# A change to a kernel

A Trainium2 kernel in Tile. Each change is traced through the code before it is run; then its result is given, and at the end why.

## The inputs

From the reference program:

~~~python
D_MODEL = 1024
BATCH = 1
SEQ = 128
DEPTH = 2
DEC_BATCH = 1
DEC_SEQ = 256
PAST_LEN = 128
GRID_W = 64
EPS = 1e-6
NEG_INF = -1e30
ROPE_BASE = 10000.0
BLOCK = 128
WINDOW = 128
HEAD_DIM = 64
RET_HEADS = 4
RET_WIDTH = RET_HEADS * HEAD_DIM
HY_WIDTH = 256
HY_ORDER = 2
HY_BANDS = 8
HY_POS_DIM = 1 + 2 * HY_BANDS
HY_FILTER_HIDDEN = 64
HY_DECAY_SLOW = 3.07
HY_DECAY_FAST = 15.35
GQA_Q_HEADS = 4
GQA_KV_HEADS = 2
GQA_GROUPS = GQA_Q_HEADS // GQA_KV_HEADS
MLA_HEADS = 4
MLA_Q_RANK = 256
MLA_KV_RANK = 128
MLA_NOPE = 64
MLA_ROPE = 32
MLA_V = 64
D_FF = 2816
RET_IN = 4 * RET_WIDTH
HY_IN = (HY_ORDER + 1) * HY_WIDTH
GQA_IN = (GQA_Q_HEADS + 2 * GQA_KV_HEADS) * HEAD_DIM
MLA_IN = MLA_Q_RANK + MLA_KV_RANK + MLA_ROPE
IN_WIDTH = RET_IN + HY_IN + GQA_IN + MLA_IN
MIX_WIDTH = RET_WIDTH + HY_WIDTH + GQA_Q_HEADS * HEAD_DIM + MLA_HEADS * MLA_V
kernel_name = 'hybrid_flow_trunk_ctx_prefix_step'
_first_inputs = setup_inputs
_narrow_inputs = setup_inputs
~~~

The reference program's inputs, by name, type and shape:

~~~text
x_prompt: float32 [1, 128, 1024]
x_sample: float32 [1, 256, 1024]
state_ret: float32 [1, 2, 2, 4, 64, 64]
cache_gqa_k: float32 [1, 2, 2, 128, 64]
cache_gqa_v: float32 [1, 2, 2, 128, 64]
cache_mla_ckv: float32 [1, 2, 128, 128]
cache_mla_krope: float32 [1, 2, 128, 32]
c: float32 [1, 1024]
c_ctx: float32 [1024]
ada_w: float32 [2, 1024, 6144]
ada_b: float32 [2, 6144]
norm_g: float32 [2, 4, 1024]
w_in: float32 [2, 1024, 2720]
ret_decay_logit: float32 [2, 2, 4]
ret_gn_g: float32 [2, 256]
hy_short_w: float32 [2, 3, 768]
hy_short_b: float32 [2, 768]
hy_w1: float32 [2, 17, 64]
hy_b1: float32 [2, 64]
hy_w2: float32 [2, 64, 64]
hy_b2: float32 [2, 64]
hy_w3: float32 [2, 64, 1024]
hy_decay: float32 [2, 2, 256]
hy_bias: float32 [2, 2, 256]
gqa_sink: float32 [2, 4]
mla_q_norm: float32 [2, 256]
mla_kv_norm: float32 [2, 128]
mla_w_uq: float32 [2, 256, 384]
mla_w_uk: float32 [2, 128, 256]
mla_w_uv: float32 [2, 128, 256]
w_out: float32 [2, 1024, 1024]
ffn_w_up: float32 [2, 1024, 5632]
ffn_conv_w: float32 [2, 3, 2816]
ffn_conv_b: float32 [2, 2816]
ffn_w_down: float32 [2, 2816, 1024]
~~~

## The kernel

This version passes the check below. Parts that the changes do not touch are left out, as marked.

~~~python
from contextlib import ExitStack, nullcontext
import numpy as np
import concourse.bass as bass
import concourse.tile as tile
from concourse import mybir
from concourse._compat import with_exitstack
F32 = mybir.dt.float32
F32R = mybir.dt.float32r
BF16 = mybir.dt.bfloat16
I32 = mybir.dt.int32
ACTF = mybir.ActivationFunctionType
ALU = mybir.AluOpType
# ... lines 13 to 18 left out
TP = 386
C0 = [0, 130, 258]
# ... lines 21 to 37 left out
ha2 lv2 ia2 W0 u1 U0 hold la2  G0 G1 U1
# ... lines 39 to 41 left out
n1 za0 xa1 xb1 mb2 hv0 sa1 c1 sb1 R1 P1 N1 qa2 iv0 b2 qb2 zv1 tv1 ya2 yb2 r2 W0 za1 p2 ta0 n2 W1 xb2 ha0 sb2
# ... lines 43 to 48 left out
iv0 yb2 n2 xa2 xb2 lv0 ha1 sa2 sb2 c2 R2 A2 hv1 ia1 P2 iv1 N2 la1 k0 zv2 za2 tv2 ta2 ha2 hv2 iv2 ia2 L3 A3 lv1
 k1 W0 lv2 la2 k2 as
# ... lines 51 to 69 left out
def _consts():
# ... lines 71 to 81 left out
    mt = np.zeros((128, 256))
    mt[64:96] = np.concatenate([cos, cos], 1).T
    mt[96:128] = np.concatenate([-sin, sin], 1).T
    c["mrope"] = mt
# ... lines 86 to 95 left out
    c["is"] = np.sin(a).T.reshape(2, 128, 128).transpose(1, 0, 2).reshape(128, 256)
# ... lines 97 to 131 left out
def _cat(d):
    off, o = {}, 0
    for k, v in d.items():
        off[k] = (o, v.shape[1])
        o += v.shape[1]
    return np.ascontiguousarray(np.concatenate([np.asarray(v, np.float32) for v in d.values()], 1)), off
def _pad(a):
    o = np.zeros((128, a.shape[1]), np.float32)
    o[:a.shape[0]] = a
# ... lines 141 to 143 left out
def _units_fm(w, cols):
    t = w[:, cols]
    n = t.shape[1] // 128
    return t.reshape(8, 128, n, 128).transpose(2, 1, 0, 3).reshape(n, 128, 1024)
def _units_tm(w, cols):
    t = w[:, cols]
    return t.reshape(8, 128, t.shape[1]).transpose(1, 0, 2)
def _layout(i):
    A = {}
# ... lines 153 to 170 left out
    ret, hy, gq, ml = 0, 1024, 1792, 2304
    r = np.arange
    gcol = gq + np.concatenate([r(0, 64), r(128, 192), r(64, 128), r(192, 256), r(256, 384)])
    fmc = np.concatenate([gcol, hy + r(768), ret + r(0, 512), ret + r(768, 1024)])
    ca = np.concatenate([ret + r(512, 768), gq + r(384, 512), ml + r(384, 416)])
# ... lines 176 to 182 left out
    lp, lm = [], []
    for l in range(DEPTH):
# ... lines 185 to 191 left out
        d["sink"] = np.broadcast_to(i["gqa_sink"][l][None], (128, 4))
        a, poff = _cat(d)
        lp.append(a)
# ... lines 195 to 200 left out
        d["wuq"] = wq.transpose(1, 0, 2, 3).reshape(128, 1024)
        d["wuk"] = i["mla_w_uk"][l]
        d["wuv"] = i["mla_w_uv"][l]
        a, moff = _cat(d)
        lm.append(a)
    A["lp"], A["lm"] = np.stack(lp), np.stack(lm)
# ... lines 207 to 223 left out
    A = {k: np.ascontiguousarray(v) for k, v in A.items()}
    return A, (coff0, coff, foff, poff, moff)
# ... lines 226 to 234 left out
def trunk(ctx: ExitStack, tc: tile.TileContext, A, O, offs, depth=DEPTH):
    nc = tc.nc
    coff0, coff, foff, poff, moff = offs
    V, S, G, T = nc.vector, nc.scalar, nc.gpsimd, nc.tensor
    per = ctx.enter_context(tc.tile_pool(name="per", reuse_waits="tile", bufs=1))
# ... lines 240 to 243 left out
    sm = ctx.enter_context(tc.tile_pool(name="sm", reuse_waits="tile", bufs=4))
    pa = ctx.enter_context(tc.tile_pool(name="pa", bufs=2, space=PSUM))
    pm = ctx.enter_context(tc.tile_pool(name="pm", bufs=5, space=PSUM))
    cst0 = per.tile([128, A["cst0"].shape[1]], F32, name="cst0")
    cst = per.tile([128, A["cst"].shape[1]], F32, name="cst")
    def cc(name, a=0, b=None):
        t, (o, w) = (cst0, coff0[name]) if name in coff0 else (cst, coff[name])
        return t[:, o + a:o + (w if b is None else b)]
# ... lines 252 to 281 left out
        S.activation(out=th0, in_=cT, func=ACTF.Tanh, scale=0.5)
        V.scalar_tensor_tensor(out=th0, in0=th0, scalar=1.0, in1=cT, op0=ALU.add, op1=ALU.mult)
# ... lines 284 to 288 left out
        S.activation(out=y, in_=ss, func=ACTF.Sqrt, scale=1.0 / d, bias=col(14))
        V.tensor_scalar(b, ss, -0.5 / d, -0.5 * EPS, ALU.mult, ALU.add)
        V.reciprocal(y, y)
        V.tensor_tensor(out=u, in0=y, in1=y, op=ALU.mult)
        V.tensor_tensor(out=u, in0=u, in1=b, op=ALU.mult)
        V.scalar_tensor_tensor(out=y, in0=u, scalar=1.5, in1=y, op0=ALU.add, op1=ALU.mult)
# ... lines 295 to 297 left out
        S.activation(out=y, in_=after, func=ACTF.Sqrt, scale=0.0, bias=col(14))
# ... lines 299 to 304 left out
    def split(src, hi, lo, eng=None):
        S.copy(hi, src)
        (eng or V).tensor_tensor(out=lo, in0=src, in1=hi, op=ALU.subtract)
# ... lines 308 to 311 left out
    def wparts(n=1024, pool=None, bufs=4):
        kw = {"bufs": bufs} if pool is not None else {}
        return [(pool or wh).tile([128, 1024], F32R, tag=g, name="w" + g, **kw)[:, 0:n] for g in ("hi", "lo")]
    def wsplit(raw, hi, lo, h, eng=None):
        n = raw.shape[1] // 2
        sl = slice(h * n, h * n + n)
        split(raw[:, sl], hi[:, sl], lo[:, sl], eng)
    def wunit(src, n=1024, pool=None, bufs=4, eng=None):
        raw = wraw(src, n)
        hi, lo = wparts(n, pool, bufs)
        for h in range(2):
            wsplit(raw, hi, lo, h, eng)
        return hi, lo
# ... lines 325 to 328 left out
    class Ada:
# ... lines 330 to 332 left out
        def load(self, k):
            rows = self.raws[k] = []
            for c in range(2):
                pool, tag = {"r": (wr, "raw"), "h": (wh, "hi"), "l": (wh, "lo")}[self.places[2 * k + c]]
                raw = pool.tile([128, 1024], F32, tag=tag, name="araw")
                nc.sync.dma_start(out=raw, in_=A["ada"][self.l, 2 * self.g + c, k])
                rows.append(raw)
# ... lines 340 to 359 left out
        def end(self):
            if self.sb is not None:
# ... lines 362 to 370 left out
            elif src is not sb:
                V.tensor_copy(sb[:, 0:256], src[:, 0:256])
                S.copy(sb[:, 256:512], src[:, 256:512])
# ... lines 374 to 447 left out
    def load_lp(l):
        t = lpp.tile([128, A["lp"].shape[2]], F32, tag="lp", name="lp")
        nc.sync.dma_start(out=t, in_=A["lp"][l])
        def get(name, a=0, b=None):
            o, w = poff[name]
            return t[:, o + a:o + (w if b is None else b)]
        return t, get
    def lp_tables(t, get):
        fh = lpp.tile([128, NF, 4], F32, tag="ffh", name="ffh")
        V.tensor_scalar(fh.rearrange("p f t -> p (f t)"), get("ffc"), 0.5, None, ALU.mult)
        lg = get("lg")
        W = lg.shape[1]
# ... lines 460 to 464 left out
        S.activation(out=e, in_=lg, func=ACTF.Abs)
        S.activation(out=e, in_=e, func=ACTF.Exp, scale=-1.0)
        V.tensor_scalar(s, e, 2.0, None, ALU.add)
        V.reciprocal(s, s)
        V.tensor_tensor(out=s, in0=e, in1=s, op=ALU.mult)
        V.tensor_tensor(out=s2, in0=s, in1=s, op=ALU.mult)
# ... lines 471 to 474 left out
        V.tensor_tensor(out=pol, in0=pol, in1=s, op=ALU.mult)
        V.scalar_tensor_tensor(out=lgt, in0=lg, scalar=0.0, in1=pol, op0=ALU.min, op1=ALU.subtract)
        return get, fh, lgt
# ... lines 478 to 488 left out
        kd = per.tile([128, 4, 2], F32, tag="kd", name="kd")
        S.activation(out=kd[:, :, 0], in_=lgt[:, 0:4], func=ACTF.Exp, scale=col(12))
        S.activation(out=kd[:, :, 1], in_=lgt[:, 4:8], func=ACTF.Exp, scale=col(13))
        return tab, kd, lgt
    def filter_steps(fp, st, sps):
        fz = fp.tile([18, 640], F32, tag="fz", name="fz")
        w2 = fp.tile([128, 128], F32, tag="fw2", name="fw2")
        wh3 = wh.tile([128, 1024], F32R, tag="hi", name="wh3")
        wl3 = wh.tile([128, 1024], F32R, tag="lo", name="wl3")
# ... lines 498 to 500 left out
        cflt = fp.tile(list(A["cflt"].shape), F32, tag="cflt", name="cflt")
# ... lines 502 to 514 left out
        def arg(j):
# ... lines 516 to 518 left out
            V.tensor_scalar(k, k, 12582912.0, None, ALU.subtract)
# ... lines 520 to 523 left out
        def sine(j):
            if j:
                hid["hi"] = fp.tile([128, 384], F32R, tag="hhi", name="hhi")
                S.activation(out=hid["hi"], in_=hid["a"], func=ACTF.Sin)
# ... lines 528 to 537 left out
        def upper3(j):
            sl = slice(512 * j, 512 * j + 512)
            S.copy(wh3[:, sl], w3[:, sl])
            G.tensor_tensor(out=wl3[:, sl], in0=w3[:, sl], in1=wh3[:, sl], op=ALU.subtract)
        def hidden():
            hid["lo"] = fp.tile([128, 384], F32R, tag="hlo", name="hlo")
            V.tensor_tensor(out=hid["lo"], in0=hid[1], in1=hid["hi"], op=ALU.subtract)
        def third(l, t, o):
# ... lines 546 to 548 left out
            mm3(ps, hid["hi"][r, ts], hid["lo"][r, ts], wh3[r, os_], wl3[r, os_], True, True)
# ... lines 550 to 557 left out
        def pair(l, t, d, eng):
            p, nm, op = ((ge, "ge", ALU.add), (go, "go", ALU.subtract))[d]
# ... lines 560 to 570 left out
        def spec_c(l, b):
            j = 3 + 3 * b
            sp[l, b] = sps[l][:, b] if sps[l] is not None else fp.tile([128, 2, 512], F32, tag="spl", name="spl", bufs=2)
# ... lines 574 to 580 left out
        def save(l, b):
            if sps[l] is None:
# ... lines 583 to 603 left out
    def half_tiles(name, pads):
        t = []
        for _ in range(2):
            a = hm.tile([128, 4, TP], F32R, tag="hm", name=name)
            if pads:
                G.tensor_copy(a[:, :, 128:130], zero8.rearrange("p (a b) -> p a b", a=4))
            t.append(a)
        return t
    def ht_tiles():
        a, b = half_tiles("hTa", True), half_tiles("hTb", True)
        hi, lo = (a[0], b[0]), (a[1], b[1])
        return [hi[k // 4][:, k % 4] for k in range(8)], [lo[k // 4][:, k % 4] for k in range(8)], hi, lo
# ... lines 616 to 651 left out
    def pre_steps(st, np_, t, ht, vsc, gsc, vsh, gsh, tag, nb):
# ... lines 653 to 655 left out
        cs_ = slice(C0[t], C0[t] + 128)
# ... lines 657 to 676 left out
        def upper(hf):
            st["end"] = S.copy(ht[2][hf][:, :, cs_], hh[hf])
        def lower(hf, eng=G):
            eng.tensor_tensor(out=ht[3][hf][:, :, cs_], in0=hh[hf], in1=ht[2][hf][:, :, cs_], op=ALU.subtract)
# ... lines 681 to 689 left out
    def fm_proj(l, u, hi, lo):
# ... lines 691 to 693 left out
        return fm_mm(wunit(A["win"][l, u]), hi, lo)
    def fm_mm(w, hi, lo):
        wh_, wl_ = w
        ps = bank("a", "fmps")
        for k in range(8):
            sl = slice(128 * k, 128 * k + 128)
            mm3(ps[:, 0:TP], wh_[:, sl], wl_[:, sl], hi[k], lo[k], k == 0, k == 7)
        return ps
    class TokProj:
        def __init__(self, l, key, n, ht):
            self.l, self.key, self.n, self.hi, self.lo = l, key, n, ht[0], ht[1]
            self.us, self.acc, self.raws = {}, {}, {}
        def src(self, c):
            return A[self.key][self.l, :, 2 * c:2 * c + 2].rearrange("p k n -> p (k n)"), 2 * self.n
        def load(self, c):
            self.us[c] = wunit(*self.src(c))
        def raw(self, c):
            self.us[c] = wraw(*self.src(c))
        def cut(self, c, h):
            if h == 0:
                self.raws[c] = self.us[c]
                self.us[c] = wparts(2 * self.n)
            wsplit(self.raws[c], *self.us[c], h)
        def part(self, c, ts):
            n = self.n
            wh_, wl_ = self.us[c]
            for t in ts:
                if t not in self.acc:
                    self.acc[t] = bank("m", "tma")
                cs_ = slice(C0[t], C0[t] + 128)
                for kk in range(2):
                    k = 2 * c + kk
                    sl = slice(n * kk, n * kk + n)
                    T.matmul(self.acc[t][:, 0:n], self.hi[k][:, cs_], wh_[:, sl], start=(k == 0), stop=False)
                    T.matmul(self.acc[t][:, 0:n], self.hi[k][:, cs_], wl_[:, sl], start=False, stop=False)
                    T.matmul(self.acc[t][:, 0:n], self.lo[k][:, cs_], wh_[:, sl], start=False, stop=(k == 7))
        def out(self, dst):
            for t in range(3):
                end = S.copy(dst[:, t, 0:self.n], self.acc[t][:, 0:self.n])
# ... lines 733 to 741 left out
    def attend(mx, my, score, nk, scale, sink, vals, k0, u):
# ... lines 743 to 749 left out
        if sink is not None:
            V.tensor_tensor(out=mxv, in0=mxv, in1=sink, op=ALU.max)
        V.tensor_scalar(negm, mxv, -scale, None, ALU.mult)
        P = [my.tile([128, 384], F32, tag="P", name="P", bufs=4)[:, 0:nk] for _ in range(4)]
# ... lines 754 to 756 left out
        if sink is not None:
            es = sm.tile([128, 4], F32, tag="es", name="es")
            V.tensor_tensor(out=es, in0=sink, in1=negm, op=ALU.add)
# ... lines 760 to 764 left out
        for hp in range(2):
            PT = mx.tile([128, 3, 2, 128], F32, tag="PT", name="PT", bufs=3)
            for r in range(2):
# ... lines 768 to 772 left out
                (S.copy if r else V.tensor_copy)(PT[:, 0:n, r], tp[:, 0:n, :])
# ... lines 774 to 779 left out
    def mla(l, mx, my, M, tmb, tma, acc):
        ckvT = my.tile([128, 512], F32, tag="ckvT", name="ckvT")
        nc.sync.dma_start(out=ckvT[:, 0:128], in_=A["ccT"][l])
        mk = my.tile([96, 4, 512], F32, tag="mk", name="mk")
# ... lines 784 to 786 left out
        sqrt_table(tma[:, 0, 0:1])
        kr = my.tile([128, 3, 96], F32, tag="kr", name="kr")
        V.memset(kr[:, :, 0:64], 0.0)
        kraw = tma[:, :, 384:416]
        nc.scalar.dma_start(out=O["o_kr"][l], in_=tma[:, 0, 384:416])
        kcv, ksv = (cc(n).rearrange("p (t d) -> p t d", t=2) for n in ("kc", "ks"))
        tmp = my.tile([128, 2, 32], F32, tag="krt", name="krt")
        V.tensor_copy(kr[:, 0, 64:96], kraw[:, 0])
        V.tensor_tensor(out=tmp[:, :, 0:16], in0=kraw[:, 1:3, 16:32], in1=ksv[:, :, 0:16], op=ALU.mult)
        V.tensor_tensor(out=tmp[:, :, 16:32], in0=kraw[:, 1:3, 0:16], in1=ksv[:, :, 16:32], op=ALU.mult)
        V.tensor_tensor(out=kr[:, 1:3, 64:96], in0=kraw[:, 1:3], in1=kcv, op=ALU.mult)
        V.tensor_tensor(out=kr[:, 1:3, 64:96], in0=kr[:, 1:3, 64:96], in1=tmp, op=ALU.add)
        yield
        ss = sm.tile([128, 6], F32, tag="mss", name="mss")
        junk = my.tile([128, 256], F32, tag="k1", name="junk", bufs=2)
# ... lines 802 to 805 left out
        V.tensor_scalar(ss[:, 3:6], ss[:, 3:6], 2.0, None, ALU.mult)
        rs = rstd(ss, 6, 256)
        mg = M("mg")
        for lo_, hi_, j in ((256, 384, 3), (0, 256, 0)):
            for t in range(3):
                V.scalar_tensor_tensor(out=tmb[:, t, lo_:hi_], in0=tmb[:, t, lo_:hi_], scalar=rs[:, j + t:j + t + 1],
                                       in1=mg[:, lo_:hi_], op0=ALU.mult, op1=ALU.mult)
        yield
        nc.scalar.dma_start(out=O["o_ckv"][l], in_=tmb[:, 0, 256:384])
        ps = bank("m", "ckt")
        for t in range(3):
            o = 384 if t == 0 else 128 * t
            T.transpose(ps[:, o:o + 128], tmb[:, t, 256:384], ident)
        S.copy(ckvT[:, 128:512], ps[:, 128:512])
        qlT = my.tile([128, 2, 384], F32, tag="qlT", name="qlT")
        for c in range(2):
            ps = bank("m", "qlt")
            for t in range(3):
                T.transpose(ps[:, T0[t]:T0[t] + 128], tmb[:, t, 128 * c:128 * c + 128], ident)
            S.copy(qlT[:, c], ps[:, 0:384])
        ps = bank("m", "krps")
        for t in range(3):
            o = 384 if t == 0 else 128 * t
            T.transpose(ps[0:96, o:o + 128], kr[:, t, :], ident)
        for h in range(4):
            (S.copy if h % 2 else V.tensor_copy)(mk[64:96, h, 128:512], ps[64:96, 128:512])
        yield
        wuk, wuv = M("wuk"), M("wuv")
        wuq = M("wuq").rearrange("p (k h m) -> p k h m", k=2, h=4)
        for hp in range(2):
            ps = bank("m", "ukps")
            T.matmul(ps, wuk[:, 128 * hp:128 * hp + 128], ckvT, start=True, stop=True)
            S.copy(mk[0:64, 2 * hp], ps[0:64])
            V.tensor_copy(mk[0:64, 2 * hp + 1], ps[64:128])
        mv = my.tile([128, 4, 256], F32, tag="mv", name="mv")
        for k in range(4):
            ps = bank("m", "uvps")
            T.matmul(ps[:, 0:256], ckvT[:, 128 * k:128 * k + 128], wuv, start=True, stop=True)
            S.copy(mv[:, k], ps[:, 0:256])
        mq = my.tile([96, 4, 384], F32, tag="mq", name="mq")
        mr = cc("mrope")
        for h in range(4):
            ps = bank("m", "uqps")
            for k in range(2):
                T.matmul(ps[:, 0:384], wuq[:, k, h], qlT[:, k], start=(k == 0), stop=(k == 1))
            S.copy(mq[:, h], ps[0:96, 0:384])
            rt = my.tile([128, 256], F32, tag="k1", name="mrt", bufs=2)
            V.tensor_tensor(out=rt[64:96], in0=ps[96:128, 128:384], in1=mr[96:128], op=ALU.mult)
            V.tensor_tensor(out=mq[64:96, h, 128:384], in0=ps[64:96, 128:384], in1=mr[64:96], op=ALU.mult)
            V.tensor_tensor(out=mq[64:96, h, 128:384], in0=mq[64:96, h, 128:384], in1=rt[64:96], op=ALU.add)
        yield
        scale = 96.0 ** -0.5
        for u in (1, 2, 0):
            def score(ps, h):
                k0, k1 = (384, 512) if u == 0 else (0, 384)
# ... lines 861 to 867 stand in the diff
        nc.sync.dma_start(out=kf[:, 386:514], in_=A["kcT"][l])
        halfs = [slice(0, 64), slice(64, 128)]
# ... lines 870 to 876 stand in the diff
            fm = kf if u == 2 else mx.tile([128, TP], F32, tag="w15", name="gfm", bufs=11)
            S.activation(out=fm[:, 0:TP], in_=ps[:, 0:TP], func=ACTF.Copy, scale=1.0 if u == 2 else 0.125)
            sw = bank("m", "gsw")
            T.matmul(sw[:, 0:256], cc("perm"), fm[:, 130:386], start=True, stop=True)
            tmp = my.tile([128, 256], F32, tag="k1", name="grt", bufs=2)
            V.tensor_tensor(out=tmp, in0=sw[:, 0:256], in1=rs_, op=ALU.mult)
            if u == 2:
                pk = bank("m", "gkt")
                T.transpose(pk[:, 0:128], fm[:, 0:128], ident)
                ko = my.tile([128, 128], F32, tag="ko", name="ko")
                S.copy(ko, pk[:, 0:128])
                nc.scalar.dma_start(out=O["o_k"][l].rearrange("g t d -> t g d"), in_=ko.rearrange("t (g d) -> t g d", g=2))
            G.tensor_tensor(out=fm[:, 130:386], in0=fm[:, 130:386], in1=rc, op=ALU.mult)
            V.tensor_tensor(out=fm[:, 130:386], in0=fm[:, 130:386], in1=tmp, op=ALU.add)
            for g in range(2):
                a, b = halfs[g], halfs[1 - g]
                if u == 2:
                    S.copy(kh[a, g], kf[a])
# ... lines 895 to 901 stand in the diff
        nc.scalar.dma_start(out=O["o_v"][l].rearrange("g t d -> t g d"),
                            in_=tma[:, 0, 256:384].rearrange("t (g d) -> t g d", g=2))
# ... lines 904 to 910 stand in the diff
                if u:
                    mo = 256 - 128 * u
                    T.matmul(ps[:, mo:mo + 128], identb, maskb[:, 128 * (u - 1):128 * u], start=False, stop=True)
            def vals(k, h):
                g = 64 * (h // 2)
                if u == 0:
                    return tma[:, 0, 256 + g:320 + g]
                return vc[:, g:g + 64] if k == 2 else tma[:, 1 + k, 256 + g:320 + g]
            attend(mx, my, score, 128 if u == 0 else 384, 1.0, sink(), vals, 4, u)
    def hyena(l, mx, my, P_, sp, hi, lo):
        x1t = my.tile([128, 3, 256], F32, tag="qlT", name="x1t")
        ut = my.tile([128, 3, 256], F32, tag="tmb", name="ut")
        x2 = []
        for j in (4, 5, 0, 1, 2, 3):
            ps = fm_proj(l, 3 + j, hi, lo)
            o = P_("hyc", 4 * j, 4 * j + 4)
            cv = mx.tile([128, TP], F32, tag="w15", name="cv", bufs=11)
            S.activation(out=cv, in_=ps[:, 0:TP], func=ACTF.Identity, scale=o[:, 1:2], bias=o[:, 3:4])
            V.scalar_tensor_tensor(out=cv[:, 1:TP], in0=ps[:, 0:TP - 1], scalar=o[:, 0:1], in1=cv[:, 1:TP], op0=ALU.mult, op1=ALU.add)
            V.scalar_tensor_tensor(out=cv[:, 0:TP - 1], in0=ps[:, 1:TP], scalar=o[:, 2:3], in1=cv[:, 0:TP - 1], op0=ALU.mult, op1=ALU.add)
            c = 128 * (j % 2)
            if j in (2, 3):
                x2.append(cv)
                continue
            fo = my.tile([128, 2, 128], F32, tag="fo", name="fo", bufs=2)
            if j >= 4:
                V.tensor_tensor(out=fo[:, 0], in0=cv[:, 258:386], in1=cv[:, 130:258][:, ::-1], op=ALU.add)
                V.tensor_tensor(out=fo[:, 1], in0=cv[:, 258:386], in1=cv[:, 130:258][:, ::-1], op=ALU.subtract)
                srcs, dst = (cv[:, 0:128], fo[:, 0], fo[:, 1]), ut
            else:
                V.tensor_copy(fo[:, 0], cv[:, 130:258][:, ::-1])
                srcs, dst = (cv[:, 0:128], cv[:, 258:386], fo[:, 0]), x1t
            pt = bank("m", "hyt")
            for t in range(3):
                T.transpose(pt[:, 128 * t:128 * t + 128], srcs[t], ident)
            S.copy(dst[:, :, c:c + 128], pt[:, 0:384].rearrange("p (t c) -> p t c", t=3))
        yield
        for o in range(2):
            next(side[0], None)
            R, I, Q = bank("m", "hyR"), bank("m", "hyI"), bank("m", "hyQ")
            for b in range(2):
                T.matmul(R[:, 256 * b:256 * b + 256], cc("fc", 128 * b, 128 * b + 128), ut[:, 1], start=True, stop=True)
                T.matmul(I[:, 256 * b:256 * b + 256], cc("fs", 128 * b, 128 * b + 128), ut[:, 2], start=True, stop=True)
            T.matmul(Q[:, 0:256], cc("pfc"), ut[:, 0], start=True, stop=True)
            T.matmul(Q[:, 256:512], cc("pfs"), ut[:, 0], start=True, stop=True)
            Y = my.tile([128, 3, 2, 256], F32, tag="mk", name="Y")
            for (re, im, sl) in ((R.rearrange("p (b c) -> p b c", b=2), I.rearrange("p (b c) -> p b c", b=2), slice(0, 2)),
                                 (Q[:, 0:256].rearrange("p (b c) -> p b c", b=1), Q[:, 256:512].rearrange("p (b c) -> p b c", b=1), slice(2, 3))):
                nb = sl.stop - sl.start
                gr, gi = sp[:, sl, 0, 256 * o:256 * o + 256], sp[:, sl, 1, 256 * o:256 * o + 256]
                t12 = my.tile([128, 2, 2, 256], F32, tag="mv", name="t12")
                t1, t2 = t12[:, 0, 0:nb], t12[:, 1, 0:nb]
                V.tensor_tensor(out=Y[:, sl, 0], in0=re, in1=gr, op=ALU.mult)
                V.tensor_tensor(out=t1, in0=im, in1=gi, op=ALU.mult)
                V.tensor_tensor(out=Y[:, sl, 0], in0=Y[:, sl, 0], in1=t1, op=ALU.subtract)
                V.tensor_tensor(out=Y[:, sl, 1], in0=re, in1=gi, op=ALU.mult)
                V.tensor_tensor(out=t2, in0=im, in1=gr, op=ALU.mult)
                G.tensor_tensor(out=Y[:, sl, 1], in0=Y[:, sl, 1], in1=t2, op=ALU.add)
            if o == 0:
                AB, pp_ = bank("m", "hyAB"), bank("m", "hyP")
                for b in range(2):
                    T.matmul(AB[:, 0:256], cc("ic", 128 * b, 128 * b + 128), Y[:, b, 0], start=(b == 0), stop=(b == 1))
                for b in range(2):
                    T.matmul(AB[:, 256:512], cc("is", 128 * b, 128 * b + 128), Y[:, b, 1], start=(b == 0), stop=(b == 1))
                T.matmul(pp_[:, 0:256], cc("pic"), Y[:, 2, 0], start=True, stop=False)
                T.matmul(pp_[:, 0:256], cc("pis"), Y[:, 2, 1], start=False, stop=True)
                bs = my.tile([128, 256], F32, tag="k1", name="hbs", bufs=2)
                S.copy(bs, AB[:, 256:512])
                z = my.tile([128, 2, 256], F32, tag="ckvT", name="hz")
                V.tensor_tensor(out=z[:, 0], in0=AB[:, 0:256], in1=bs, op=ALU.subtract)
                V.tensor_tensor(out=z[:, 1], in0=AB[:, 0:256], in1=bs, op=ALU.add)
                V.tensor_tensor(out=z, in0=z, in1=x1t[:, 1:3], op=ALU.mult)
                ut = my.tile([128, 3, 256], F32, tag="mq", name="ut")
                V.tensor_tensor(out=ut[:, 0], in0=pp_[:, 0:256], in1=x1t[:, 0], op=ALU.mult)
                V.tensor_tensor(out=ut[:, 1], in0=z[:, 0], in1=z[:, 1], op=ALU.add)
                V.tensor_tensor(out=ut[:, 2], in0=z[:, 0], in1=z[:, 1], op=ALU.subtract)
            else:
                for c in range(2):
                    cs_ = slice(128 * c, 128 * c + 128)
                    F_ = bank("m", "hyF")
                    for b in range(2):
                        T.matmul(F_[:, 0:128], Y[:, b, 0, cs_], cc("ic", 128 * b, 128 * b + 128), start=(b == 0), stop=(b == 1))
                    for b in range(2):
                        T.matmul(F_[:, 128:256], Y[:, b, 1, cs_], cc("is", 128 * b, 128 * b + 128), start=(b == 0), stop=(b == 1))
                    T.matmul(F_[:, 256:384], Y[:, 2, 0, cs_], cc("pic"), start=True, stop=False)
                    T.matmul(F_[:, 256:384], Y[:, 2, 1, cs_], cc("pis"), start=False, stop=True)
                    bs = my.tile([128, 128], F32, tag="hbs2", name="hbs2")
                    S.copy(bs, F_[:, 128:256])
                    d = my.tile([128, 2, 128], F32, tag="hd", name="hd")
                    V.tensor_tensor(out=d[:, 0], in0=F_[:, 0:128], in1=bs, op=ALU.subtract)
                    V.tensor_tensor(out=d[:, 1], in0=F_[:, 0:128], in1=bs, op=ALU.add)
                    z = mx.tile([128, 384], F32, tag="w15", name="hzf", bufs=11)
                    V.tensor_tensor(out=z[:, 0:128], in0=F_[:, 256:384], in1=x2[c][:, 0:128], op=ALU.mult)
                    V.tensor_tensor(out=z[:, 128:256], in0=d[:, 1][:, ::-1], in1=x2[c][:, 130:258], op=ALU.mult)
# ... lines 1005 to 1015 stand in the diff
            m = mu.rearrange("p (t h) -> p t h", t=3) if n == 12 else mu
            V.tensor_reduce(out=m, in_=src, op=ALU.add, axis=AX.X)
            V.tensor_scalar(mu, mu, 1.0 / 64, None, ALU.mult)
            V.tensor_tensor(out=dst, in0=src, in1=m.unsqueeze(3 if n == 12 else 2).to_broadcast(list(dst.shape)), op=ALU.subtract)
        gnh = sm.tile([128, 2], F32, tag="rgn", name="rgn", bufs=1)
        V.tensor_scalar(gnh, P_("gn"), 0.5, None, ALU.mult)
        q, k, sg = [], [], []
        for j in range(6):
            ps = fm_proj(l, 9 + j, hi, lo)
            f = mx.tile([128, TP], F32, tag="w15", name=f"rf{j}", bufs=11)
            if j < 4:
                S.activation(out=f, in_=ps[:, 0:TP], func=ACTF.Copy, scale=1.0 if j < 2 else 0.125)
                (q if j < 2 else k).append(f)
            else:
                th = mx.tile([128, TP], F32, tag="w15", name="rth", bufs=11)
                S.activation(out=f, in_=ps[:, 0:TP], func=ACTF.Copy, scale=gnh[:, j - 4:j - 3])
                S.activation(out=th, in_=ps[:, 0:TP], func=ACTF.Tanh, scale=0.5)
                V.scalar_tensor_tensor(out=f, in0=th, scalar=1.0, in1=f, op0=ALU.add, op1=ALU.mult)
                sg.append(f)
        yield
        pack = mx.tile([128, 2048], F32, tag="gqk", name="rpack")
        qd = pack[:, 0:1024].rearrange("p (a b c) -> p a b c", a=2, b=2)
        vd = pack[:, 1024:1536].rearrange("p (h a e) -> p h a e", h=4, a=2)
        ktm = pack[:, 1536:1792]
        st = pack[:, 1792:2048].rearrange("p (a b e) -> p a b e", a=2, b=2)
        for pr in range(2):
            for dr in range(2):
                S.activation(out=qd[:, pr, dr], in_=cc("iup")[:, ::1 - 2 * dr], func=ACTF.Exp,
                             scale=lgt[:, 8 + 2 * pr + dr:9 + 2 * pr + dr])
                G.tensor_tensor(out=qd[:, pr, dr], in0=q[pr][:, 130:386], in1=qd[:, pr, dr], op=ALU.mult)
        kt = bank("a", "rkt")
        for pr in range(2):
            T.transpose(kt[:, 128 * pr:128 * pr + 128], k[pr][:, 0:128], ident)
        S.copy(ktm, kt[:, 0:256])
        v0 = tma[:, 0, 0:256].rearrange("p (h e) -> p h e", h=4)
        for dr in range(2):
            V.tensor_tensor(out=vd[:, :, dr], in0=v0, in1=kd[:, :, dr:dr + 1].to_broadcast([128, 4, 64]), op=ALU.mult)
        stp = bank("a", "rst")
        for pr in range(2):
            for r in range(2):
                h = 2 * pr + r
                T.matmul(stp[64 * r:64 * r + 64, 128 * pr:128 * pr + 128], ktm[:, 64 * h:64 * h + 64],
                         vd[:, h].rearrange("p a e -> p (a e)"), start=True, stop=True)
        S.copy(st.rearrange("p a b e -> p (a b e)"), stp[:, 0:256])
        for h in range(4):
            r = 64 * (h % 2)
            nc.scalar.dma_start(out=O["o_state"][l, :, h].rearrange("r d e -> d r e"), in_=st[r:r + 64, h // 2])
        W0 = []
        pc = [bank("a", "rpc") for _ in range(2)]
        for pr in range(2):
            for b in range(2):
                r = slice(64 * b, 64 * b + 64)
# ... lines 1068 to 1074 stand in the diff
        outs = []
        for pr in range(2):
            sc = [bank("a", "rsc") for _ in range(2)]
            W = [mx.tile([128, 2, 256], F32, tag="PT", name="rW", bufs=3) for _ in range(2)]
            for j in range(2):
                for b in range(2):
                    r = slice(64 * b, 64 * b + 64)
                    T.matmul(sc[b][:, 256 * j:256 * j + 256], k[pr][r, C0[1 + j]:C0[1 + j] + 128], q[pr][r, 130:386], start=True, stop=True)
            for b in range(2):
                for j in range(2):
                    V.tensor_tensor(out=W[b][:, j], in0=sc[b][:, 256 * j:256 * j + 256],
                                    in1=tab[:, 2 * pr + b, 128 - 128 * j:384 - 128 * j], op=ALU.mult)
            o = bank("m", "rob")
            hs = [slice(64 * (2 * pr + b), 64 * (2 * pr + b) + 64) for b in range(2)]
            for b in range(2):
                T.matmul(o[64 * b:64 * b + 64, 0:128], vcn[:, 0, hs[b]], W0[b][:, pr], start=True, stop=True)
            for j in range(2):
                for b in range(2):
                    T.matmul(o[64 * b:64 * b + 64, 128:384], vcn[:, 1 + j, hs[b]], W[b][:, j], start=(j == 0), stop=False)
            for dr in range(2):
                for b in range(2):
                    r = slice(64 * b, 64 * b + 64)
                    T.matmul(o[r, 128:384], s4[r, pr, dr], qd[r, pr, dr], start=False, stop=(dr == 1))
            sq, y = (mx.tile([128, 384], F32, tag="w15", name=n, bufs=11) for n in ("rsq", "ry"))
            S.activation(out=sq, in_=o[:, 0:384], func=ACTF.Square)
            for t in range(3):
                T.matmul(o[:, 384 + 2 * t:386 + 2 * t], sq[:, 128 * t:128 * t + 128], cc("two"), start=True, stop=True)
            outs.append((o, y, rstd(o[:, 384:390], 6, 64)))
        for pr in range(2):
            o, y, rs = outs[pr]
            rb = bank("a", "rrb")
            for t in range(3):
                for b in range(2):
                    T.matmul(rb[64 * b:64 * b + 64, 128 * t:128 * t + 128], rs[:, 2 * t + b:2 * t + b + 1].to_broadcast([128, 64]),
                             ident, start=True, stop=True)
            for x0, x1, g0 in ((0, 128, 0), (128, 384, 130)):
                V.tensor_tensor(out=y[:, x0:x1], in0=rb[:, x0:x1], in1=sg[pr][:, g0:g0 + x1 - x0], op=ALU.mult)
            V.tensor_tensor(out=y, in0=o[:, 0:384], in1=y, op=ALU.mult)
            a, b_ = mix_tiles(pr)
            split(y, a[:, 0:384], b_[:, 0:384])
    def down_step(acc, w, a, offs_, first, last, ts=(0, 1, 2), halves_=(0, 1)):
        wh_, wl_ = w
        ah, al = a
        for t in ts:
            cs_ = slice(offs_[t], offs_[t] + 128)
            for h in halves_:
                hs = slice(512 * h, 512 * h + 512)
                T.matmul(acc[t][h], ah[:, cs_], wh_[:, hs], start=first, stop=False)
                T.matmul(acc[t][h], ah[:, cs_], wl_[:, hs], start=False, stop=False)
                T.matmul(acc[t][h], al[:, cs_], wh_[:, hs], start=False, stop=last)
    def up_mm(ps, w, ht, a, b, ks=range(8), first=True, last=True):
        for j, k in enumerate(ks):
            sl = slice(128 * k, 128 * k + 128)
            mm3(ps[:, a:b], w[0][:, sl], w[1][:, sl], ht[0][k][:, a:b], ht[1][k][:, a:b],
                first and j == 0, last and j == len(ks) - 1)
    def gate_act(fx, ps, f, fh):
        c = fx.tile([128, TP], F32, tag="fc", name="fc", bufs=2)
        th = fx.tile([128, TP], F32, tag="fth", name="fth")
        S.activation(out=c, in_=ps[:, 0:TP], func=ACTF.Identity, scale=fh[:, f, 1:2], bias=fh[:, f, 3:4])
        V.scalar_tensor_tensor(out=c[:, 1:TP], in0=ps[:, 0:TP - 1], scalar=fh[:, f, 0:1], in1=c[:, 1:TP], op0=ALU.mult, op1=ALU.add)
        V.scalar_tensor_tensor(out=c[:, 0:TP - 1], in0=ps[:, 1:TP], scalar=fh[:, f, 2:3], in1=c[:, 0:TP - 1], op0=ALU.mult, op1=ALU.add)
        S.activation(out=th, in_=c, func=ACTF.Tanh)
        V.scalar_tensor_tensor(out=c, in0=th, scalar=1.0, in1=c, op0=ALU.add, op1=ALU.mult)
# ... lines 1138 to 1141 left out
    KO = 4
    side = [iter(()), 0]
    CORE = {mybir.EngineType.PE, mybir.EngineType.DVE, mybir.EngineType.Activation}
    vecs, ahead = {}, {}
    def idle():
        ps = bank("a", "wps")
        for _ in range(8):
            T.matmul(ps[:, 0:128], identb, identb, start=True, stop=True)
    sd = dr.tile([DEPTH, 128, 3, 2, 512], F32, name="sd")
    with tc.tile_pool(name="fp", bufs=1) as fp:
        sps = [per.tile([128, 3, 2, 512], F32, tag="spec", name="spec")]
        sps += [None] * (depth - 1)
        xp = open_x()
        with tc.tile_pool(name="pn", bufs=2) as np_:
            more, steps = {}, [{} for _ in range(3)]
            filter_steps(fp, more, sps)
            ht = ht_tiles()
            a0 = Ada(0, 0, "hlhlrrrrrhlhlrrr")
            pj = TokProj(0, "wta", 416, ht)
            wz = fp.tile([128, 512], BF16, tag="wz", name="wz")
            def warm():
                wp = bank("m", "wps")
                for _ in range(1):
                    T.matmul(wp, wz[:, 0:128], wz, start=True, stop=True)
            more["W"] = warm
            more["Lcst0"] = lambda: nc.sync.dma_start(out=cst0, in_=A["cst0"])
            more["LcT"] = lambda: nc.sync.dma_start(out=cT, in_=A["cT"])
            more["cs"] = silu_c
            more["Wz"] = lambda: V.memset(wz, 0.0)
            more["idb"] = lambda: V.tensor_copy(identb, ident)
            for t in range(3):
                more[f"x{t}"] = lambda t=t: load_x(A["x"], nc.sync, (t,))
            for k in range(8):
                more[f"a{k}"] = lambda k=k: a0.load(k)
                more[f"A{k}"] = lambda k=k: a0.mm(k)
            for c in range(3):
                more[f"wt{c}"] = lambda c=c: pj.raw(c)
                for t in range(3):
                    more[f"K{c}{t}"] = lambda c=c, t=t: pj.part(c, (t,))
                for h in range(2):
                    more[f"ct{2 * c + h}"] = lambda c=c, h=h: pj.cut(c, h)
            more["ab"] = a0.load_end
            more["as"] = a0.end
            more["aT"] = a0.columns
            more["vc"] = lambda: a0.vec(vecs)
            for t in range(3):
                pre_steps(steps[t], np_, t, ht, lambda: vecs[0, 0], 2, lambda: vecs[0, 0], 0, "m", (2, 2, 2))
            with tc.manual_schedule(engines=CORE | {mybir.EngineType.SP, mybir.EngineType.Pool}):
                in_order(START_ORDER, steps, more)
        sp = sps[0]
        close_x(xp, False)
    for l in range(depth):
        hi, lo = ht[0:2]
        if l:
            close_x(xp, True)
# ... lines 1197 to 1206 stand in the diff
            jobs = [ada_last(ahead.pop((l, 1)), vecs)] if l else [ada(Ada(l, 1), vecs), ada(Ada(l, 2), vecs)]
            side[:] = [(s for j in jobs for s in j), 0]
            tma = mx.tile([128, 3, 416], F32, tag="tma", name="tma")
            tmb = my.tile([128, 3, 384], F32, tag="tmb", name="tmb")
# ... lines 1211 to 1217 stand in the diff
                    wb.raw(c)
                wa.cut(3, 0)
# ... lines 1220 to 1226 stand in the diff
                    nc.sync.dma_start(out=cst, in_=A["cst"])
                wb.cut(0, 0)
                wb.cut(0, 1)
                wa.out(tma)
                wb.part(0, (0, 1, 2))
                uw.append(wraw(A["win"][l, 0]))
                for c in range(1, 4):
                    wb.cut(c, 0)
                    wb.cut(c, 1)
                    wb.part(c, (0, 1, 2))
                next(ml)
                us.append(wparts())
                wsplit(uw[0], *us[0], 0)
                wsplit(uw[0], *us[0], 1)
                next(ml)
                us.append(wparts())
                wsplit(uw[1], *us[1], 0)
                wsplit(uw[1], *us[1], 1)
                next(gq)
                next(ml)
                next(gq)
                next(ml)
                end = V.tensor_copy(zero8, zero8)
            if l == 0:
                mkf = hm.tile([128, 256], F32, tag="hm", name="mkf")
                nc.sync.dma_start(out=mkf, in_=A["mask"])
                with tc.issue_after(end.ins):
                    V.tensor_copy(maskb, mkf)
                    lp0 = load_lp(0)
                get = lp0[1]
            else:
                get, fh, lgt = lps
            run(ml)
            run(gq)
            if l == 0:
# ... lines 1262 to 1268 stand in the diff
            run(hyg)
            side[0] = iter(())
            myc.__exit__(None, None, None)
            run(reg)
            wqc = tc.tile_pool(name="wq", reuse_waits="tile", bufs=4, side="right")
            wq = wqc.__enter__()
            gg = gate_tiles(wq)
            b6 = [bank("m" if i < 5 else "n", "acc") for i in range(6)]
            acc = [b6[0:2], [b6[2], b6[5]], b6[3:5]]
            with tc.manual_schedule(engines={mybir.EngineType.SP}):
                early = [(wunit(A["wout"][l, k]), mixout[k]) for k in (6, 7, 4)]
                for ts in ((0, 1), (2,)):
                    for j, e in enumerate(early):
                        down_step(acc, *e, T0, j == 0, False, ts)
                ws = [(wunit(A["wout"][l, k]), mixout[k]) for k in (5, 2, 3)]
                ws += [(wunit(A["wout"][l, k], 1024, wq), mixout[k]) for k in (0, 1)]
                up_w = [wunit(A["wup"][l, u], 1024, wq) for u in (0, NF)]
                for r in range(2):
                    gate_load(gg, 2 * (l % 2), r)
        vec1, vec2 = vecs[l, 1], vecs[l, 2]
        xp = open_x()
        load_x(xd if l else A["x"], nc.sync)
        with ExitStack() as ph:
            np_ = ph.enter_context(tc.tile_pool(name="pn2", reuse_waits="tile", bufs=2))
            ht = ht_tiles()
            steps, more = [{} for _ in range(3)], {}
            first = {}
            def out_part(t, h):
                if h == 0:
                    for j in range(3):
                        down_step(acc, *ws[j], T0, False, False, (t,))
                for j in range(3, 5):
                    down_step(acc, *ws[j], T0, False, j == 4, (t,), (h,))
            for t in range(3):
                post_steps(steps[t], np_, t, acc, gg, (2, 4, 4))
                pre_steps(steps[t], np_, t, ht, lambda: vec2, 0, lambda: vec1, 2, "m", (2, 4, 4))
                steps[t]["ma"], steps[t]["mb"] = (lambda t=t: out_part(t, 0)), (lambda t=t: out_part(t, 1))
            def up_part(n, w, a, b, q):
                if n not in first:
                    first[n] = bank("m", n + "ps")
                up_mm(first[n], w, ht, a, b, range(4 - 4 * q, 8 - 4 * q), q == 0, q == 1)
            up_cut = 258 if l + 1 < depth else 130
            for n, w in zip("gu", up_w):
                for q in range(2):
                    more[f"{n}{q}"] = lambda n=n, w=w, q=q: up_part(n, w, 0, up_cut, q)
                    more[f"{n.upper()}{q}"] = lambda n=n, w=w, q=q: up_part(n, w, up_cut, TP, q)
            for j in range(12):
                more[f"W{j}"] = idle
            if l + 1 < depth:
                a = ahead[l + 1, 1] = Ada(l + 1, 1, "rrrhlhlh" + "r" * 8)
                for k in range(KO):
                    more[f"L{k}"] = lambda k=k: a.load(k)
                    more[f"A{k}"] = lambda k=k: a.mm(k, "a", KO - 1)
                more["hold"] = lambda: a.hold(KO)
            with tc.manual_schedule(engines=CORE):
                in_order(OUT_ORDER if l + 1 < depth else OUT_LAST_ORDER, steps, more)
        wqc.__exit__(None, None, None)
        with ExitStack() as ph:
# ... lines 1327 to 1333 left out
            for f in range(NF):
# ... lines 1335 to 1343 left out
                else:
                    pg, pu = bank("a", "gps"), bank("a", "ups")
                    up_mm(pg, wg, ht, 0, TP)
# ... lines 1347 to 1349 left out
                    if f <= NF - STAG:
                        down_step(acc, wd[f - 1], act[f - 1], C0, f == 1, False)
                    up_mm(pu, wu, ht, 0, TP)
                V.tensor_tensor(out=c, in0=pu[:, 0:TP], in1=c, op=ALU.mult)
                ah = fx.tile([128, TP], F32R, tag="fah", name="fah", bufs=STAG)
                al = fx.tile([128, TP], F32R, tag="fal", name="fal", bufs=STAG)
# ... lines 1356 to 1364 left out
                if l + 1 < depth:
                    if f == 4:
                        sp = per.tile([128, 3, 2, 512], F32, tag="spec", name="spec")
                        nc.sync.dma_start(out=sp, in_=sd[l + 1])
                        lps = lp_tables(*load_lp(l + 1))
                        rt = retention_tables(lps[2], av, tag="avr", bufs=2)
# ... lines 1371 to 1384 left out
            def ffn_part(t, h):
                for f in range(NF - STAG, NF):
                    down_step(acc, wd[f], act[f], C0, False, f == NF - 1, (t,), (h,))
# ... lines 1388 to 1393 left out
            if not last:
# ... lines 1395 to 1399 left out
                more["W0"] = idle
# ... lines 1401 to 1403 left out
def _build(arrays, offs, depth=DEPTH):
    import concourse.bacc as bacc
    nc = bacc.Bacc("TRN2", target_bir_lowering=False, num_devices=1)
    A = {k: nc.dram_tensor(f"in_{k}_dram", v.shape, F32, kind="ExternalInput").ap() for k, v in arrays.items()}
# ... lines 1408 to 1428 left out
~~~

## The check

Each version is built for the chip and then run in the instruction-level simulator with its race detector on. The run must end, and the outputs must be finite and agree with the reference within bounds. A version can fail by a data race, a semaphore race, a deadlock, NaN or inf, wrong values, a read of memory that it has not written, or a refusal by the build. The simulator fills memory that was never written with NaN and refuses most reads of bytes that still belong to an earlier tile. Tile gives a tile its slot at its first write; tiles of one tag take their slots in the order in which the code first writes them, while other ready work may be reordered; a deadlock over slots is found when the kernel is built.

## Change 1, to the kernel above

~~~diff
--- before.py
+++ after.py
@@ -861,7 +861,7 @@
                 T.matmul(ps[:, 0:k1 - k0], mq[:, h, T0[u]:T0[u] + 128], mk[:, h, k0:k1], start=True, stop=True)
             attend(mx, my, score, 128 if u == 0 else 384, scale, None,
                    lambda k, h: mv[:, 3 if u == 0 else k, 64 * h:64 * h + 64], 6, u)
-    def gqa(l, mx, my, M, hi, lo, tma, sink, ws):
+    def gqa(l, mx, my, mt, M, hi, lo, tma, sink, ws):
         kf = my.tile([128, 514], F32, tag="mq", name="gkf")
         gqk = mx.tile([128, 4, 514], F32R, tag="gqk", name="gqk")
         kh, kl = gqk[:, 0:2], gqk[:, 2:4]
@@ -870,7 +870,7 @@
         for g in range(2):
             G.memset(kl[halfs[1 - g], g].bitcast(F32), 0.0)
         yield
-        qs = {}
+        qs = None
         rc, rs_ = cc("rc"), cc("rs")
         for u in (2, 0, 1):
             ps = fm_mm(ws.pop(0), hi, lo) if ws else fm_proj(l, u, hi, lo)
@@ -895,7 +895,9 @@
                     V.tensor_copy(kh[b, g], kf[a])
                     V.tensor_tensor(out=kl[a, g], in0=kf[a], in1=kh[a, g], op=ALU.subtract)
                 else:
-                    q = qs[2 * g + u] = mx.tile([128, TP], F32R, tag="w15", name=f"gq{2 * g + u}", bufs=11)
+                    if qs is None:
+                        qs = mt.tile([128, 4, TP], F32R, tag="mw", name="gqs")
+                    q = qs[:, 2 * g + u]
                     S.copy(q[a], fm[a])
                     V.tensor_tensor(out=q[b], in0=fm[a], in1=q[a], op=ALU.subtract)
             yield
@@ -904,7 +906,7 @@
         vc = M("vc")
         for u in (1, 2, 0):
             def score(ps, h):
-                q, g = qs[h][:, C0[u]:C0[u] + 128], h // 2
+                q, g = qs[:, h, C0[u]:C0[u] + 128], h // 2
                 k0, n = (0, 128) if u == 0 else (130, 384)
                 T.matmul(ps[:, 0:n], q, kh[:, g, k0:k0 + n], start=True, stop=False)
                 T.matmul(ps[:, 0:n], q, kl[:, g, k0:k0 + n], start=False, stop=(u == 0))
@@ -1005,11 +1007,12 @@
                     V.tensor_tensor(out=z[:, 256:384], in0=d[:, 0], in1=x2[c][:, 258:386], op=ALU.mult)
                     a, b_ = mix_tiles(2 + c)
                     split(z, a[:, 0:384], b_[:, 0:384])
-    def retention(l, mx, M, P_, rt, hi, lo, tma):
+    def retention(l, mx, mt, M, P_, rt, hi, lo, tma):
         tab, kd, lgt = rt
         v4 = tma[:, :, 0:256].rearrange("p t (h e) -> p t h e", h=4)
-        vcn = M("wuq")[:, 0:768].rearrange("p (t c) -> p t c", t=3)
-        s0c = M("wuq")[:, 768:1024]
+        own = mt.tile([128, 1536], F32, tag="mw", name="rown")
+        vcn = own[:, 0:768].rearrange("p (t c) -> p t c", t=3)
+        s0c = own[:, 768:1024]
         s0 = M("s0").rearrange("p (a e) -> p a e", a=4)
         for src, dst, n in ((v4, vcn.rearrange("p t (h e) -> p t h e", h=4), 12), (s0, s0c.rearrange("p (a e) -> p a e", a=4), 4)):
             mu = sm.tile([128, 12], F32, tag="rmu", name="rmu", bufs=1)[:, 0:n]
@@ -1068,7 +1071,7 @@
                 T.matmul(pc[b][:, 128 * pr:128 * pr + 128], k[pr][r, 0:128], q[pr][r, 0:128], start=True, stop=True)
         tabs = tab.rearrange("p (a b) c -> p a b c", b=2)
         for b in range(2):
-            W0.append(M(("wuk", "wuv")[b]).rearrange("p (a c) -> p a c", a=2))
+            W0.append(own[:, 1024 + 256 * b:1280 + 256 * b].rearrange("p (a c) -> p a c", a=2))
             V.tensor_tensor(out=W0[b], in0=pc[b][:, 0:256].rearrange("p (a c) -> p a c", a=2), in1=tabs[:, :, b, 128:256], op=ALU.mult)
         s4 = s0c.rearrange("p (a b e) -> p a b e", a=2, b=2)
         sqrt_table(qd[:, 1, 1, 0:1])
@@ -1197,10 +1200,12 @@
         mixout.clear()
         with ExitStack() as ph:
             mt = ph.enter_context(tc.tile_pool(name="mt", reuse_waits="tile", bufs=1))
-            lmt = mt.tile([128, A["lm"].shape[2]], F32, tag="lm", name="lm")
+            lsp = moff["wuq"][0]
+            lmt = mt.tile([128, lsp], F32, tag="lm", name="lm")
+            mwt = mt.tile([128, 4 * TP], F32, tag="mw", name="mw")
             def M(name):
                 o, w = moff[name]
-                return lmt[:, o:o + w]
+                return lmt[:, o:o + w] if o < lsp else mwt[:, o - lsp:o - lsp + w]
             mx = ph.enter_context(tc.tile_pool(name="mx", reuse_waits="tile", bufs=1))
             myc = tc.tile_pool(name="my", reuse_waits="tile", bufs=1, side="right")
             my = myc.__enter__()
@@ -1211,7 +1216,7 @@
             wa, wb = pj, TokProj(l, "wtb", 384, ht)
             us = []
             ml = mla(l, mx, my, M, tmb, tma, wb.acc)
-            gq = gqa(l, mx, my, M, hi, lo, tma, lambda: get("sink"), us)
+            gq = gqa(l, mx, my, mt, M, hi, lo, tma, lambda: get("sink"), us)
             with tc.manual_schedule(engines=CORE | {mybir.EngineType.SP}):
                 wa.raw(3)
                 for c in range(4):
@@ -1220,7 +1225,8 @@
                 wa.cut(3, 1)
                 wa.part(3, (0, 1, 2))
                 uw = [wraw(A["win"][l, 2])]
-                nc.sync.dma_start(out=lmt, in_=A["lm"][l])
+                nc.sync.dma_start(out=lmt, in_=A["lm"][l, :, 0:lsp])
+                nc.sync.dma_start(out=mwt[:, 0:1536], in_=A["lm"][l, :, lsp:lsp + 1536])
                 next(ml)
                 next(gq)
                 if l == 0:
@@ -1262,7 +1268,7 @@
                 _, fh, lgt = lp_tables(*lp0)
                 rt = retention_tables(lgt, mx, tag="w15", bufs=11)
             hyg = hyena(l, mx, my, get, sp, hi, lo)
-            reg = retention(l, mx, M, get, rt, hi, lo, tma)
+            reg = retention(l, mx, mt, M, get, rt, hi, lo, tma)
             next(hyg)
             next(reg)
             run(side[0])
~~~

### Trace

1. Hunks in diff order.
 - `gqa` gains a parameter `mt`.
 - `qs = {}` becomes `qs = None`.
 - The four `w15` query tiles become one `[128, 4, TP]` F32R tile `gqs`, pool `mt`, tag `mw`.
 - `score` indexes `qs[:, h, ...]`.
 - `retention` gains `mt` and takes `own`, `[128, 1536]` F32, tag `mw`, for `vcn` and `s0c`.
 - `W0[b]` moves to `own[:, 1024 + 256 * b:1280 + 256 * b]`.
 - `lmt` shrinks to `lsp` columns, and a new tile `mwt`, `[128, 1544]`, tag `mw`, takes the rest. `M` picks between them.
 - The calls pass `mt`.
 - The single weight DMA splits into two.

2. Does `M` map every name correctly? The `_layout` lines end with `wuq` (reshaped to 1024 columns), `wuk`, `wuv`, and then `_cat(d)`. `_cat` gives offsets in insertion order, so `lsp` is the offset of `wuq`. `wuk` is used as two 128-column slices, so it is 256 wide. `wuv` produces `ps[:, 0:256]`, so it is 256 wide too. The tail is 1024 + 256 + 256 = 1536, matching `lsp:lsp + 1536`. Inside `mwt`, `wuq` is 0:1024, `wuk` 1024:1280 and `wuv` 1280:1536. Columns 1536:1544 are never written, and `M` never returns them. `mg`, `vc` and `s0` must come before `wuq`, because nothing is added after `wuv`; they are therefore in `lmt`. The mapping closes.

3. Are the shapes in the new views right? `gqs` holds 4 x 386 = 1544 elements. `qs[:, 2 * g + u]` with g and u in 0..1 gives slots 0..3, and `score` reads slot `h` at `C0[u]` with width 128, the same columns as before. Each slot is filled on both partition halves, by `S.copy(q[a], ...)` and the subtraction into `q[b]`. In `own`, the 768 + 256 + 256 + 256 columns end at 1536. The views close.

4. Does space become a problem? `lm` loses 1536 x 4 = 6144 bytes and `mw` adds 1544 x 4 = 6176, a growth of 32 bytes per partition; `w15` keeps its 11 slots. The growth is small and the total cannot be formed from the printed lines.

5. What shares the slot? The pool is `tile_pool(name="mt", reuse_waits="tile", bufs=1)`, so tag `mw` has one slot. Three tiles pass through it: `mwt` (first write is the DMA after `lmt`), `gqs` (first write is `S.copy(q[a], fm[a])` on the first trip with u not 2), then `own`. Each must wait for the release of the one before, and a release depends on all accessors of that tile. The question is whether the last reads of `mwt` precede the first write of `gqs`.

6. Where are the reads of `mwt`? All are in `mla`, between the yield after the `krps` block and the yield after the `mq` loop: `wuk[:, 128 * hp:...]`, `wuv` and `wuq[:, k, h]`, each an operand of `T.matmul`.

7. Which `next(ml)` runs that section? The printed yields come after `kr`, after the `mg` scaling, after `krps` and after the `mq` loop. The first `next(ml)` stands before `wa.out(tma)`, the first write of `tma`. If it ran to the yield after `kr`, it would read `tma` through `sqrt_table(tma[:, 0, 0:1])` and `kraw` before anything wrote it. So a yield must lie in the unprinted lines 784 to 786, after the cache loads. That is an inference from printed lines of a version that passes. The count is then:
 - `next(ml)` 1: the loads.
 - `next(ml)` 2: the `kr` section, after `wb.part`.
 - `next(ml)` 3: the `mg` section.
 - `next(ml)` 4: the transposes up to `krps`.
 - `next(ml)` 5: the `wuk`, `wuv`, `wuq` section.

8. Which `next(gq)` writes `gqs`? The first stops after the `kl` memsets. The second runs u = 2, which takes the branch with `kh` and `kl`. The third runs u = 0: `qs is None`, so `gqs` is created and `S.copy(q[a], fm[a])` with slot 0 writes it. `us` agrees: its entries come from `win[l, 2]` and `win[l, 0]`, one for each trip.

9. The code order at the end of the block is `next(gq)`, `next(ml)`, `next(gq)`, `next(ml)`. That is u = 2, the `krps` section, u = 0, then the weight section. The first write of `gqs` thus stands before every matmul that reads `mwt`.

10. Could the engines reorder it away? The block is `tc.manual_schedule(engines=CORE | {mybir.EngineType.SP})`, and CORE contains PE, DVE and Activation, so the order written holds on these engines. ScalarE is moreover strict FIFO in the Trainium skill's PSUM page. On ScalarE the copy into `gqs` sits ahead of `S.copy(mk[0:64, 2 * hp], ps[0:64])`, `S.copy(mv[:, k], ...)` and `S.copy(mq[:, h], ...)`.

11. Could PE run ahead and finish the `mwt` reads while ScalarE waits? Those reads fill 2 `ukps`, 4 `uvps` and 4 `uqps` banks, ten in all, from `bank("m", ...)`. The PSUM pool `pm` has `bufs=5`. The sixth bank at latest needs an earlier one drained, and each `ukps`, `uvps` and `uqps` bank has a ScalarE copy among its readers. Those copies queue behind the write to `gqs`. So the `gqs` write waits for the `mwt` release, the release waits for `uqps` matmuls, those wait for banks, and the banks wait for ScalarE copies behind the `gqs` write. The cycle closes already at l = 0.

12. Would `own` add another? `next(reg)` follows `run(gq)`, so the last `score` read of `gqs` is written in code before `own`; `vcn` and `s0c` read `tma` and `lmt`, not the old weights. `W0` now owns fresh columns and is written before use. `s0` stays in `lmt`. That handover is in order.

13. Weighing: the indices, widths and the `gqs` to `own` handover hold. The `mwt` to `gqs` handover does not, since the one-slot tag is asked for a new tile while the old one still has readers later in fixed order. It is certain on every schedule the manual block allows, and Tile finds such slot cycles when the kernel is built. The only dependence is the inferred yield in step 7, which the `tma` order supports. The forecast is a deadlock over the `mw` slot.

Verdict before the run: it deadlocks (chance of passing: 5 in 100).

### Result

The version deadlocked.

~~~text
DeadlockException: Deadlock detected!
Tile rgn_7044 (needed by I-7045, InstTensorScalarPtr from kernel.py::1024) is waiting for a slot of tag 'rgn' (without tag= or offset=, a tile's tag is its name) of pool 'sm' (bufs=1); all of that tag's slots are held by rgn_1927.
Tile rmu_1923 (needed by I-1924, InstTensorReduce from kernel.py::1020) is waiting for a slot of tag 'rmu' (without tag= or offset=, a tile's tag is its name) of pool 'sm' (bufs=1); all of that tag's slots are held by rmu_1919.
Tile rpack_2361 (needed by I-2374, InstTensorTensor from kernel.py::1055) is waiting for a slot of tag 'gqk' of pool 'mx' (bufs=1); all of that tag's slots are held by gqk_746.
Tile kd_3613 (needed by I-3614, InstActivation from kernel.py::490) is waiting for a slot of tag 'kd' (without tag= or offset=, a tile's tag is its name) of pool 'per' (bufs=1); all of that tag's slots are held by kd_1613.
Tile spec_3548 (needed by I-3549, InstDMACopy from kernel.py::1374) is waiting for a slot of tag 'spec' (without tag= or offset=, a tile's tag is its name) of pool 'per' (bufs=1); all of that tag's slots are held by spec_100.
Tile gqs_1006 (needed by I-1007, InstTensorCopy from kernel.py::901) is waiting for a slot of tag 'mw' of pool 'mt' (bufs=1); all of that tag's slots are held by mw_689.
Tile uvps_1029 (needed by I-1030, InstMatmult from kernel.py::843) is waiting for a slot of tag 'm' of pool 'pm' (bufs=5); all of that tag's slots are held by ukps_1011, ukps_1015, uvps_1020, uvps_1023, uvps_1026.
Tile fo_1769 (needed by I-1770, InstTensorCopy from kernel.py::943) is waiting for a slot of tag 'fo' (without tag= or offset=, a tile's tag is its name) of pool 'my' (bufs=2); all of that tag's slots are held by fo_1663, fo_1716.
[cut]
~~~

## Trying a fix

Step 11 found this cycle, resting on the order in step 9: gqs_1006 (I-1007, line 901) waits for the 'mw' slot held by mw_689, while uvps_1029 (line 843) finds all five 'm' banks held. The repair tried here places the weight section before the u = 0 trip.

~~~diff
--- before.py
+++ after.py
@@ -1251,6 +1251,6 @@
                 next(gq)
                 next(ml)
+                next(ml)
                 next(gq)
-                next(ml)
                 end = V.tensor_copy(zero8, zero8)
             if l == 0:
~~~

All matmuls on wuq, wuk and wuv now stand before the first write of gqs, and the five banks drain through copies no longer queued behind it. The tag mq still passes from gkf, last used at u = 2, to mla's tile, and own still follows the gqs scores. The u = 0 weights are held longer, but no other weight pair is cut in between. Left-out code, the growth of 32 bytes and a hidden second fault remain the risks. Chance of passing: 88 in 100.

The patched version passed the check.

The run confirms that the swapped `next(gq)` and `next(ml)` remove the deadlock and that the added 32 bytes per partition fit; the patched version was not run on a chip. The patch cures the fault and keeps the whole change. It gives up the written order in which the u = 0 trip preceded the weight section.

## Why change 1 failed

The rule is Tile's: a slot passes on only after every accessor of its old tile. Where `manual_schedule` fixes an engine's order, that order comes from the code. A first write that waits for a slot must therefore not stand ahead of work that the old tile's last reads need. In the kernel before the change, the queries sat in four `w15` tiles and shared no slot with the weights.

On a chip. The build stops while the instructions are being ordered, so no program exists and nothing reaches a chip.

The trace in hindsight. Steps 9 to 11 decided it, and they hold: the query copy stands before the weight reads in code, and the sixth bank cannot be had. Step 7 rested on a yield inferred in left-out lines; the ids in the message settle it, since `gqs_1006` comes just before `ukps_1011`. Step 4 left the space total open; the patched version passed, so the growth fits.

To carry over. When a change puts a new tile on a tag whose slots are all held, list the last accesses of the tile whose slot it must take. Check that none of them, and nothing that they need, is queued behind the new tile's first write. Follow generator `next` calls and any PSUM banks whose drains queue behind that write. An access written later in the code is harmless if neither it nor anything it needs waits behind that write.
